# A change to a kernel

A Trainium2 kernel in raw Bass. Each change is traced through the code before it is run; then its result is given, and at the end why.

## The inputs

From the reference program:

~~~python
D_MODEL = 1024
BATCH = 1
SEQ = 256
DEPTH = 2
CHUNK = 64
N_MEM = 256
N_BRANCH = 5
BRANCH_WIDTH = D_MODEL // 2
N_HEADS = 4
HEAD_DIM = BRANCH_WIDTH // N_HEADS
SB_BLOCK = 128
GMLP_BLOCK = 128
GM_GROUPS = 4
CONV_WIDTH = 4
ROPE_BASE = 10000.0
EPS = 1e-6
_first_inputs = first_inputs
_narrow_inputs = first_inputs
XA_HEADS = 4
XA_HD = D_MODEL // XA_HEADS
W_A = D_MODEL
H_A = 8
HD_A = W_A // H_A
CONV_A = 4
C_RG = 8.0
W_B = D_MODEL // 2
POOL_WINDOWS = (2, 4, 8, 16)
G_B = len(POOL_WINDOWS)
HD_B = W_B // G_B
IN_AB = 2 * W_A + W_B
OUT_AB = W_A + W_B
CONV_C = 31
D_FF = 3 * D_MODEL
CONV_F = 3
N_EVEN = (DEPTH + 1) // 2
N_ODD = DEPTH // 2
_drawn_inputs = setup_inputs
def setup_inputs(seed=0):
    out = dict(first_inputs(seed))
    for name, value in second_inputs(seed + 1).items():
        if name != "x":
            out[name + "_2"] = value
    return out
def setup_inputs(seed=0):
    import zlib
    import numpy as np
    out = dict(_drawn_inputs(seed))
    spreads = {}
    factors = {'ab_norm_2': 6.898,
     'a_conv_b_2': 4.79,
     'a_gate_x_b_2': 8.0,
     'a_gate_a_b_2': 8.0,
     'b_group_b_2': 8.0,
     'c_norm_2': 25.709,
     'c_b_pw1_2': 47.451,
     'c_dw_b_2': 36.162,
     'c_ln_g_2': 33.012,
     'c_ln_b_2': 64.0,
     'c_b_pw2_2': 52.904,
     'xa_norm_2': 8.0,
     'xa_mem_norm_2': 8.0,
     'f_norm_2': 4.029,
     'f_dw_b_2': 8.0,
     'final_norm_2': 7.738}
    for name, (base, spread) in spreads.items():
        noise = np.random.default_rng([zlib.crc32(name.encode()), seed]).standard_normal(out[name].shape)
        drawn = base * np.exp(spread * noise) if base else spread * noise
        out[name] = jnp.asarray(drawn.astype(out[name].dtype))
    for name, factor in factors.items():
        out[name] = (out[name] * factor).astype(out[name].dtype)
    return out
~~~

## The kernel

This version passes the check below. Parts that the changes do not touch are left out, as marked.

~~~python
import concourse.bass as bass
import numpy as np
from concourse import mybir
from contextlib import ExitStack
F32 = mybir.dt.float32
F32R = mybir.dt.float32r
I32 = mybir.dt.int32
ACT = mybir.ActivationFunctionType
ALU = mybir.AluOpType
AX = mybir.AxisListType
P = 128
S, D = 256, 1024
# ... lines 13 to 15 left out
H, HD = 4, P
EPS = 1e-6
# ... lines 18 to 23 left out
TRI = 3 * P
# ... lines 25 to 32 left out
C_ID, C_TRI, C_LKM, C_NB, C_MLN, C_GMM = 0, 128, 256, 640, 1024, 1152
C_DEC, C_INV, C_ONE = 1280, 2304, 2368
# ... lines 35 to 40 left out
    for at, inner, valid, other in ((C_LKM, -1.0, 0.0, -1.0), (C_NB, 0.0, -BIG, 0.0)):
# ... lines 42 to 48 left out
        at = C_DEC + 2 * P * h
# ... lines 50 to 75 left out
    def at(self, name, stage=None):
        return self.known[stage or self.stage, name] if self.known else 1
# ... lines 78 to 83 left out
def build(nc, A, out, known):
    kn = known or [None] * 4
    now = [None]
    PC, SC, VC, GC = (Count(kn[i], now) for i in range(4))
    ctx = ExitStack()
    with ctx:
        def sb(name, shape, dt=F32):
            return ctx.enter_context(nc.sbuf_tensor(name, shape, dt))
        def sem(name):
            return ctx.enter_context(nc.semaphore(name))
        xs = sb("x_tokens", [P, NT, D])
        h_hi = sb("h_hi", [P, KD, S], F32R)
        h_lo = sb("h_lo", [P, KD, S], F32R)
        memT = sb("mem_features", [P, KD, S])
        with nc.sbuf_tensor("weights_lo", [P, RAW, 1024], F32R) as low_of_raw:
            w_lo = low_of_raw
        raw = sb("weights_raw", [P, RAW, 1024])
        w_hi = sb("weights_hi", [P, SPLIT, 1024], F32R)
        with nc.sbuf_tensor("arena_parts", [P, 24, 1024], F32R) as parts_of_arena:
            arr = parts_of_arena
        arena = sb("arena", [P, 24, 1024])
        with nc.sbuf_tensor("constants_parts", [P, C_ALL], F32R) as parts_of_constants:
            mask_r = parts_of_constants[:, C_MLN:C_MLN + P]
        cst = sb("constants_sb", [P, C_ALL])
        wsT = sb("spatial_weights", [P, 4, P])
        with nc.sbuf_tensor("ident_parts", [P, P], F32R) as over_rows:
            ident_r = over_rows
        rows = sb("vector_rows", [P, P])
        rows2 = sb("vector_rows_2", [P, 6 * P])
        cols = sb("vector_columns", [P, 104])
        cols2 = sb("vector_columns_2", [P, 616])
        brow = sb("row_vectors", [P, 2048])
        trig = sb("cos_sin", [P, 2, NT, 64])
        pos_i = sb("positions_int", [P, NT], I32)
# ... lines 118 to 128 stand in the diff
        hi_done, lo_done = sem("hi_done"), sem("lo_done")
        ident_in, const_in, x0_in, x1_in, mem_in = (sem(n) for n in ("ident_in", "const_in", "x0_in", "x1_in", "mem_in"))
        gain_in, pos_in, bif_in, rows_in, rows2_in, mem2_in = (sem(n) for n in ("gain_in", "pos_in", "bif_in", "rows_in", "rows2_in", "mem2_in"))
        brow_in, win_in, out_done = (sem(n) for n in ("brow_in", "win_in", "out_done"))
        def sec(i, n=1):
            return arena[:, i:i + n, :].rearrange("p a n -> p (a n)")
        def tok(i):
            return arena[:, i, :].rearrange("p (t n) -> p t n", t=NT)
# ... lines 137 to 140 left out
        def featr(i, n=1):
            return arr[:, i:i + n, :].rearrange("p a (j s) -> p (a j) s", s=S)
        def rows_of(i, n=2):
            return sec(i, n).rearrange("p (t n) -> p t n", t=NT)
        def con(at, n=P):
# ... lines 146 to 150 left out
        ident, ones = con(C_ID), con(C_ONE)
# ... lines 152 to 172 left out
        for l in range(DEPTH):
            ORDER[f"L{l}"] = ((pick("cols", 0) if l == 0 else two("mk")) + four("hT") + (pick("cols", 1) if l == 0 else []) + two("sbq", "sbk") + pick("mlif", 0)
# ... lines 175 to 180 left out
            ORDER[f"X{l}"] = (pick("v", 2, 3) + four("hT", "q") + pick("s", 0, 1) + pick("p", 0, 1) + pick("s", 2, 3) + pick("oT", 0, 1)
                              + pick("p", 2, 3) + pick("o", 0, 1) + pick("oT", 2, 3) + pick("o", 2, 3))
            ORDER[f"F{l}"] = ((pick("k", 0, 1) if l == 0 else []) + four("hT", "o")
                              + [g for j in range(6) for g in two(f"g{j}", f"u{j}")])
        ORDER["AB"] = (pick("k", 0, 1) + four("hT") + two("pu") + four("rec") + pick("k", 2, 3) + two("pl")
                       + four("ga", "gx", "gate") + pick("v", 0, 1) + four("o"))
        ORDER["C"] = (pick("k", 2, 3) + four("hT") + pick("cb", 0) + pick("ca", 0) + pick("y", 0) + pick("cb", 1) + pick("ca", 1)
# ... lines 188 to 192 left out
        for stage in ("L0", "L1", "AB", "X0", "F0", "C", "X1", "F1"):
            for name, i in ORDER[stage]:
# ... lines 195 to 197 left out
                else:
                    own = range(BANKS)
                    if stage[0] == "F":
                        own = [4 + i] if name in ("o", "k") or (stage, name) == ("F1", "hT") else range(4)
                    b = min((b for b in own if b not in held), key=lambda b: touched[b])
                    BEFORE[stage, name, i] = last.get(b)
                    if name in HELD.values() or (stage[0] == "X" and name == "v") or (stage, name) == ("C", "y"):
                        held.add(b)
# ... lines 206 to 315 left out
        def splitter(C, emit):
# ... lines 317 to 320 left out
            def for_tile(name, i, stage=None):
                n, u = PC.split_at((name, i), stage), PC.unit_at((name, i), stage)
# ... lines 323 to 325 left out
            def past(name, i, more, stage=None):
                if known:
                    up_to(PC.split_at((name, i), stage) + more)
# ... lines 329 to 331 left out
        def _(sp):
# ... lines 333 to 335 left out
            for n, (split, src) in enumerate(UNITS):
# ... lines 337 to 339 left out
                if n >= RAW:
                    sp.wait_ge(pe_done, PC.at(n - RAW, "unit"))
# ... lines 342 to 346 left out
                else:
                    sp.dma_start(dst, src).then_inc(raw_full[r], 16)
            sp.wait_ge(vec_done, VC.at("final0", "end"))
            sp.dma_start(out[0][0:P, :], rows_of(0)[:, 0, :]).then_inc(out_done, 16)
            sp.wait_ge(act_done, SC.at("half", "end"))
            sp.dma_start(out[0][P:S, 0:W], rows_of(0)[:, 1, 0:W]).then_inc(out_done, 16)
            sp.wait_ge(vec_done, VC.at("final1", "end"))
            sp.dma_start(out[0][P:S, W:D], rows_of(0)[:, 1, W:D]).then_inc(out_done, 16)
            sp.wait_ge(out_done, 48)
# ... lines 356 to 362 stand in the diff
            for l in range(DEPTH):
                for src, r0, n in ((A["norm_pre"][l].rearrange(r128, c=P), 0, 8),
                                   (A["mem_norm"][l].rearrange(r128, c=P), 8, 8),
                                   (A["conv_q"][l].rearrange("k (r c) -> (k r) c", c=P), 16, 16),
                                   (A["conv_k"][l].rearrange("k (r c) -> (k r) c", c=P), 32, 16),
                                   (A["gm_bs"][l], 48, 4)):
                    pool.dma_start(rows[52 * l + r0:52 * l + r0 + n, :], src).then_inc(rows_in, 16)
            for n, name in enumerate(("b_igate", "b_fgate")):
# ... lines 371 to 376 left out
            def layer_rows(l):
                for name, o, n in (("norm_post", 0, D), ("gm_ln_g", D, W), ("gm_ln_b", D + W, W)):
                    pool.dma_start(brow[:, o:o + n], A[name][l].rearrange("(a n) -> a n", a=1).to_broadcast([P, n]))\
# ... lines 380 to 408 left out
                assert at == 120
            pool.wait_ge(pe_done, PC.at(("cols", 0), "L0"))
            for dst, src in todo:
                pool.dma_start(dst, src).then_inc(rows2_in, 16)
            assert len(todo) * 16 == ROWS2
            for l in range(DEPTH):
                GC.enter(f"L{l}")
                if l:
                    pool.wait_ge(pe_done, PC.at(("up4", 3), "L0"))
# ... lines 418 to 423 stand in the diff
            pool.dma_start(sec(17), A["windows"]).then_inc(win_in, 16)
            pool.wait_ge(vec_done, VC.at("res", "L1"))
            pool.dma_start(brow[:, 0:D], A["c_b_pw2_2"].to_broadcast([P, D])).then_inc(brow_in, 16)
            def diagonals(ft, ds):
                for d in ds:
                    c = COL_C + 48 + 8 * (30 - d) + ft
                    ins = nc.gpsimd.tensor_scalar(diag(ft, d), ident, cols2[:, c:c + 1], 1.0, ALU.mult, ALU.mult)
                ins.then_inc(pool_done, GC(f"diag{ft}{ds[0]}"))
            pool.dma_start(brow[:, D:2 * D], A["final_norm_2"].rearrange("(a d) -> a d", a=1).to_broadcast([P, D]))\
                .then_inc(brow_in, 16)
            GC.enter("C")
            pool.wait_ge(pe_done, PC.at(("oT", 3), "X0"))
            diagonals(5, range(31))
            diagonals(7, range(16))
            pool.wait_ge(pe_done, PC.at(("o", 3), "F0"))
            diagonals(6, range(31))
            pool.wait_ge(pe_done, PC.at(("hT", 3)))
# ... lines 441 to 445 left out
            for d in range(1, 31):
                c = COL_C + 48 + 8 * (30 - d) + ft
                nc.gpsimd.tensor_scalar(tap[:, d:S], feat(2, 2)[:, ft, 0:S - d], cols2[:, c:c + 1], 1.0, ALU.mult, ALU.mult)\
                    .then_inc(pool_done, GC())
                pool.wait_ge(pool_done, GC.n)
                nc.gpsimd.tensor_tensor(yp[:, d:S], yp[:, d:S], tap[:, d:S], ALU.add)\
                    .then_inc(pool_done, GC(*([f"dw{ft}"] if d == 30 else [])))
                pool.wait_ge(pool_done, GC.n)
            pool.wait_ge(brow_in, 8 * 16)
            pool.wait_ge(vec_done, VC.at("xn1"))
            for t in range(NT):
                nc.gpsimd.tensor_tensor(xs[:, t, :], xs[:, t, :], brow[:, 0:D], ALU.add).then_inc(pool_done, GC(f"bias{t}"))
        @block.scalar
        def _(act):
            def link(ins, *names):
                ins.then_inc(act_done, SC(*names))
                act.wait_ge(act_done, SC.n)
            def emit(q, n):
                act.wait_ge(raw_full[n % RAW], 16 * (n // RAW + 1))
                if q >= SPLIT:
                    act.wait_ge(pe_done, PC.at(SPLITS[q - SPLIT], "unit"))
# ... lines 467 to 472 left out
            def filled(name, i=0, more=None):
# ... lines 474 to 477 left out
                act.wait_ge(pe_done, PC.at((name, i)))
# ... lines 479 to 518 left out
            def gains(col, c):
                for i in range(4):
                    b = halves(filled("hT", i, 2))
                    for j in range(2):
                        k = 2 * i + j
                        link(nc.scalar.activation(h_hi[:, k, :], b[:, j, :], ACT.Copy, scale=c[:, col + k:col + k + 1]),
                             *(["hT%d" % i] if j else []))
# ... lines 526 to 533 left out
            def layer(l):
                SC.enter(f"L{l}")
                if l == 0:
                    act.wait_ge(pool_done, GC.at("eps"))
# ... lines 538 to 560 left out
                link(nc.scalar.activation(gr[:, 1, :], gr[:, 0, :], ACT.Abs))
                link(nc.scalar.activation(gr[:, 1, :], gr[:, 1, :], ACT.Exp, scale=-1.0))
                link(nc.scalar.activation(gr[:, 1, :], gr[:, 1, :], ACT.Ln, bias=1.0), "mlf.ln")
# ... lines 564 to 596 left out
                for h in range(H):
                    e = sbr[:, h * TRI:(h + 1) * TRI]
                    b = filled("sbs", h)
                    link(nc.scalar.activation(e, b[:, 0:TRI], ACT.Abs))
# ... lines 601 to 612 left out
                for h in range(H):
                    e = sbr[:, h * TRI:(h + 1) * TRI]
# ... lines 615 to 626 left out
                for h in range(H):
                    b = filled("mld", h)
                    o = h * TRI
                    link(nc.scalar.activation(mlr[:, o:o + S], b[:, 0:S], ACT.Exp, bias=st[:, 3, h:h + 1]))
                    link(nc.scalar.activation(mlr[:, o + S:o + TRI], b[:, S:TRI], ACT.Exp, bias=st[:, 3, H + h:H + h + 1]),
# ... lines 632 to 651 left out
                def head_norm(name):
                    log_exp_table()
                    act.wait_ge(vec_done, after_vec(name + ".cen"))
                    act.wait_ge(pool_done, GC.at("mloz"))
# ... lines 656 to 686 left out
                def gates(b):
# ... lines 688 to 692 left out
                    elif b == 0:
                        act.wait_ge(pool_done, GC.at("mloz"))
# ... lines 695 to 878 left out
        def _(dve):
            def link(ins, *names):
                ins.then_inc(vec_done, VC(*names))
                dve.wait_ge(vec_done, VC.n)
            tt, ts, stt = nc.vector.tensor_tensor, nc.vector.tensor_scalar, nc.vector.scalar_tensor_tensor
            def emit(q, n):
                dve.wait_ge(hi_done, q + 1)
                w = width(n)
                if w < W:
                    tt(spread(w_lo[:, n % RAW, W:2 * W]), gate_columns(n), spread(w_hi[:, q % SPLIT, 0:W]).bitcast(F32), ALU.subtract)\
                        .then_inc(lo_done, 1)
                    return
                tt(w_lo[:, n % RAW, 0:w], raw[:, n % RAW, 0:w], w_hi[:, q % SPLIT, 0:w].bitcast(F32), ALU.subtract)\
                    .then_inc(lo_done, 1)
            up_to, for_tile, past = splitter(VC, emit)
            def filled(name, i=0, more=None):
# ... lines 895 to 898 left out
                dve.wait_ge(pe_done, PC.at((name, i)))
# ... lines 900 to 903 left out
            def base(name, t, stage=None):
                dve.wait_ge(act_done, after_act(f"{name}.ss0{t}", stage))
                link(ts(st[:, 9, t:t + 1], st[:, 8, 2 * t:2 * t + 1], 1.0 / D, EPS, ALU.mult, ALU.add), f"{'next' if stage else name}.base{t}")
# ... lines 907 to 915 left out
            def low_part(col, c):
                for i in range(4):
                    b = halves(filled("hT", i, 2))
                    dve.wait_ge(act_done, after_act("hT%d" % i))
                    for j in range(2):
                        k = 2 * i + j
                        link(stt(h_lo[:, k, :], b[:, j, :], c[:, col + k:col + k + 1], h_hi[:, k, :].bitcast(F32),
                                 ALU.mult, ALU.subtract), *([("free", "hT", i), "h_lo%d" % i] if j else []))
            def mem_low(dst, col, c):
                for k in range(KD):
                    dve.wait_ge(act_done, after_act(f"n_hi{k}"))
                    link(stt(dst[1][:, k, :], memT[:, k, :], c[:, col + k:col + k + 1], dst[0][:, k, :].bitcast(F32),
                             ALU.mult, ALU.subtract), *([f"n_lo{k // 2}"] if k % 2 else []))
            def low_of_bank(name, i, hi, lo, waits, *marks):
                b = halves(filled(name, i))
                dve.wait_ge(act_done, after_act(waits))
                link(tt(lo, b, hi.bitcast(F32), ALU.subtract), ("free", name, i), *marks)
            xn = rows_of(22)
            cosv, sinv = (trig[:, a].unsqueeze(2).to_broadcast([P, NT, H, 64]) for a in range(2))
            def angles():
# ... lines 936 to 943 left out
                link(ts(n, ang, float(1 / (2 * np.pi)), MAGIC, ALU.mult, ALU.add))
                link(ts(n, n, MAGIC, None, ALU.subtract))
# ... lines 946 to 949 left out
                link(stt(r, n, -c1_, ang, ALU.mult, ALU.add))
                link(stt(r, n, -c2_, r, ALU.mult, ALU.add))
                link(stt(r, n, -c3_, r, ALU.mult, ALU.add))
# ... lines 953 to 955 left out
                link(ts(r, r, float(np.pi / 2), None, ALU.add))
                link(ts(n, r, float(np.pi), float(-2 * np.pi), ALU.is_gt, ALU.mult))
                link(tt(r, r, n, ALU.add))
                link(ts(cs[:, 0], r, PI, -PI, ALU.min, ALU.max), "trig.in")
            def residual(then):
                for n, t in pieces("X"):
# ... lines 962 to 968 left out
                    link(tt(xv, b[:, :], xv, ALU.add), ("free", "o", 2 * n + t), f"res{n}{t}")
            def layer(l):
# ... lines 971 to 973 left out
                b = filled("mlif")
                dve.wait_ge(bif_in, 4 * 16)
                link(ts(gr[:, 0, :], b[32:32 + H, 0:S], bif[32:32 + H, l:l + 1], None, ALU.add), "mlf")
                link(ts(gr[:, 2, :], b[0:H, 0:S], bif[0:H, l:l + 1], None, ALU.add), ("free", "mlif", 0))
                dve.wait_ge(act_done, after_act("mlf.ln"))
                link(stt(gr[:, 0, :], gr[:, 0, :], 0.0, gr[:, 1, :], ALU.min, ALU.subtract))
                link(ts(gr[:, 1, :], gr[:, 0, :], 0.0, 1.0, ALU.mult, ALU.add))
                link(nc.vector.tensor_tensor_scan(gr[:, 3, :], gr[:, 1, :], gr[:, 0, :], 0.0, ALU.mult, ALU.add))
                link(tt(gr[:, 2, :], gr[:, 2, :], gr[:, 3, :], ALU.subtract))
# ... lines 983 to 994 stand in the diff
                    angles()
                else:
                    lc = cols2[:, COL_AB + 64:COL_AB + 72]
                    link(ts(lam[:, 1, :], lc, -1.0, 0.0, ALU.mult, ALU.max))
                    dve.wait_ge(act_done, after_act("lam.ln"))
                    link(tt(lam[:, 1, :], lam[:, 1, :], lam[:, 0, :], ALU.add))
                    link(ts(lam[:, 2, :], lam[:, 1, :], -8.0, None, ALU.mult))
                    link(ts(lam[:, 3, :], lam[:, 1, :], 8.0, None, ALU.mult), "lam")
                if l == 0:
                    hi, lo = M_HL["L0"]
                    for i in range(4):
                        b = halves(filled("memT", i))
                        for j in range(2):
                            k = 2 * i + j
                            dve.wait_ge(act_done, after_act(f"m_hi{k | 1}"))
                            link(stt(lo[:, k, :], b[:, j, :], cols[:, 8 + k:9 + k], hi[:, k, :].bitcast(F32),
                                     ALU.mult, ALU.subtract), *([("free", "memT", i), f"m_lo{i}"] if j else []))
                sbr = sec(13, 2)
                for h in range(H):
                    e = sbr[:, h * TRI:(h + 1) * TRI]
                    b = bank(VC, "sbs", h)
                    dve.wait_ge(act_done, after_act(f"sbln{h}"))
                    link(stt(e, b[:, 0:TRI], 0.0, e, ALU.max, ALU.add))
                    link(tt(e, e, con(C_LKM, TRI), ALU.mult), f"sblk{h}")
                def conv(n, name, s):
                    for i in range(2):
                        b = halves(filled(name, i))
                        for j in range(2):
                            ft = 2 * i + j
                            dve.wait_ge(act_done, after_act(f"{name}.tap{ft | 1}"))
                            for d in range(1, 4):
# ... lines 1026 to 1030 left out
                                link(stt(y, b[:, j, 0:S - d], cols[:, c:c + 1], y, ALU.mult, ALU.add), *marks)
                conv(0, "mlq", 11)
                conv(1, "mlk", 12)
                for h in range(H):
                    e = sbr[:, h * TRI:(h + 1) * TRI]
                    b = filled("sbw", h)
                    link(stt(e, b[:, 0:TRI], 0.0, con(C_NB, TRI), ALU.min, ALU.add), f"sblog{h}", ("free", "sbw", h))
# ... lines 1038 to 1042 left out
                for h in range(H):
                    e = mlr[:, h * TRI:(h + 1) * TRI]
                    b = filled("mls", h)
                    dve.wait_ge(act_done, after_act(f"mld{h}"))
                    link(stt(e, b[:, 0:TRI], HD ** -0.5, e, ALU.mult, ALU.mult), f"mlsc{h}", ("free", "mls", h))
                def rotary(name, s, d):
# ... lines 1049 to 1052 left out
                    for t in range(NT):
                        link(tt(t1[:, t], x2[:, t], sinv[:, t], ALU.mult))
                        link(tt(y1[:, t], x1[:, t], cosv[:, t], ALU.mult))
                        link(tt(y1[:, t], y1[:, t], t1[:, t], ALU.subtract))
                        link(tt(t2[:, t], x2[:, t], cosv[:, t], ALU.mult))
                        link(tt(y2[:, t], x1[:, t], sinv[:, t], ALU.mult))
                        link(tt(y2[:, t], y2[:, t], t2[:, t], ALU.add), *([name + "r"] if t else []))
# ... lines 1060 to 1065 left out
                def head_norm(name, gate):
                    hb = sec(22).rearrange("p (g n) -> p g n", g=8)
                    link(nc.vector.tensor_reduce(st[:, 6, :], hb, AX.X, ALU.add))
                    link(ts(st[:, 6, :], st[:, 6, :], 1.0 / HD, None, ALU.mult))
                    link(tt(hb, hb, st[:, 6, :].unsqueeze(2).to_broadcast([P, 8, HD]), ALU.subtract), name + ".cen")
                    dve.wait_ge(act_done, after_act(name + ".sq"))
                    link(nc.vector.tensor_reduce(st[:, 6, :], sec(9).rearrange("p (g n) -> p g n", g=8), AX.X, ALU.add))
                    link(ts(st[:, 0, :], st[:, 6, :], 1.0 / HD, EPS, ALU.mult, ALU.add), name + ".ms")
                    dve.wait_ge(act_done, after_act(name + ".rstd"))
                    link(tt(hb, hb, st[:, 1, :].unsqueeze(2).to_broadcast([P, 8, HD]), ALU.mult))
                    link(tt(sec(gate), sec(gate), sec(22), ALU.mult), name + ".y")
                for i in range(4):
                    b = summed(filled("mly", i))[:, :, 0:HD]
                    t, h = i // 2, i % 2 * 2
                    link(tt(tok4(22)[:, t, h:h + 2], b, st[:, 2, 2 * i:2 * i + 2].unsqueeze(2).to_broadcast([P, 2, HD]), ALU.mult),
                         ("free", "mly", i))
                dve.wait_ge(pool_done, GC.at("mloz"))
# ... lines 1083 to 1087 left out
                for t in range(NT):
                    link(ts(st[:, 0, t:t + 1], st[:, 7, 2 * t + 1:2 * t + 2], EPS, None, ALU.add), *(["gm.ms"] if t else []))
                for h in range(H):
                    e = sbr[:, h * TRI:(h + 1) * TRI]
# ... lines 1092 to 1094 left out
                    link(tt(e[:, S:TRI], b[:, S:TRI], dec[:, 0:P], ALU.mult), f"rtsc{h}", ("free", "rts", h))
                dve.wait_ge(act_done, after_act("gm.rstd"))
                for t in range(NT):
                    link(ts(tok(20)[:, t, :], tok(20)[:, t, :], st[:, 7, 2 * t:2 * t + 1], st[:, 1, t:t + 1], ALU.subtract, ALU.mult))
                dve.wait_ge(brow_in, (l + 1) * 48)
                for o, op in ((D, ALU.mult), (D + W, ALU.add)):
                    for t in range(NT):
                        link(tt(tok(20)[:, t, :], tok(20)[:, t, :], brow[:, o:o + W], op), *(["gmln"] if t and op == ALU.add else []))
                b = quarters(filled("wsT"))
                link(tt(wsT[:, :, :], b, con(C_GMM).unsqueeze(1).to_broadcast([P, 4, P]), ALU.mult), "wsT", ("free", "wsT", 0))
# ... lines 1105 to 1109 left out
                for t in range(NT):
                    b = filled("gmy", t)
                    for g in range(4):
                        v = tok4(19)[:, t, g, :]
                        c = 52 * l + 48 + g
                        link(stt(v, b[:, g * P:(g + 1) * P], cols[:, c:c + 1], v, ALU.add, ALU.mult),
# ... lines 1116 to 1132 left out
                def merge(b, tiles=(0, 1, 2, 3)):
                    g = rows_of(8 if b % 2 == 0 else 19)
                    for i in tiles:
# ... lines 1136 to 1142 left out
                        else:
                            link(tt(gv, u[:, :], gv, ALU.mult), ("free", f"up{b}", i))
                            link(tt(mv, mv, gv, ALU.add), *marks)
# ... lines 1146 to 1178 left out
                for t in range(NT):
                    dve.wait_ge(act_done, after_act(f"post.rstd{t}"))
                    for n in range(2):
# ... lines 1182 to 1185 left out
                        link(stt(xs[:, t, at], o[:, t, at], st[:, 1, t:t + 1], xs[:, t, at], ALU.mult, ALU.add), f"res{n}{t}",
# ... lines 1187 to 1195 left out
            for d in range(4):
                w = 2 ** d
                dst = feat(13 + d % 2)
                link(tt(dst[:, d:4, w:S], src[:, d:4, w:S], src[:, d:4, 0:S - w], ALU.add))
# ... lines 1200 to 1202 left out
                link(tt(feat(16)[:, d, :], feat(16)[:, d, :], feat(12)[:, d, :], ALU.subtract), *(["pm"] if d == 3 else []))
                src = dst
            for i in range(4):
                b = halves(filled("rec", i))
                for j in range(2):
                    ft = 2 * i + j
                    dve.wait_ge(act_done, after_act(f"rec.tap{ft | 1}"))
                    for d in range(1, 4):
                        c = COL_AB + 8 + 8 * (3 - d) + ft
                        y = feat(2, 2)[:, ft, d:S]
                        link(stt(y, b[:, j, 0:S - d], cols2[:, c:c + 1], y, ALU.mult, ALU.add),
                             *([("free", "rec", i), f"xr{i}"] if d == 3 and j == 1 else []))
            for i in range(2):
                b = halves(filled("pl", i))
                for j in range(2):
                    g = 2 * i + j
                    link(ts(feat(12)[:, g, :], b[:, j, :], cols2[:, COL_AB + 72 + g:COL_AB + 73 + g],
                            cols2[:, COL_AB + 76 + g:COL_AB + 77 + g], ALU.add, ALU.mult),
                         *([("free", "pl", i)] if j else []))
            link(nc.vector.tensor_copy(YB_HL[0], feat(12)))
            link(tt(YB_HL[1], feat(12), YB_HL[0].bitcast(F32), ALU.subtract), "yb_lo")
# ... lines 1224 to 1226 left out
            for n in range(2):
                dve.wait_ge(act_done, after_act(f"a{n}"))
                link(tt(sec(2 + n), sec(16 + n), sec(16 + n), ALU.mult))
                link(stt(sec(10 + n), sec(2 + n), 1.0, sec(10 + n), ALU.add, ALU.mult), f"mult2{n}")
            for n in range(2):
                dve.wait_ge(act_done, after_act(f"mult{n}"))
                link(tt(sec(8 + n), sec(8 + n), sec(10 + n), ALU.mult))
                for k in range(4 * n, 4 * n + 4):
                    link(nc.vector.tensor_tensor_scan(feat(10, 2)[:, k, :], feat(16, 2)[:, k, :], feat(8, 2)[:, k, :], 0.0,
                                                      ALU.mult, ALU.add))
# ... lines 1237 to 1239 left out
            for n in range(2):
                dve.wait_ge(act_done, after_act(f"ya{n}hi"))
                link(tt(h_lo[:, 4 * n:4 * n + 4, :], feat(10 + n), h_hi[:, 4 * n:4 * n + 4, :].bitcast(F32), ALU.subtract), f"ya{n}lo")
# ... lines 1243 to 1268 left out
            def ffn(l):
# ... lines 1270 to 1273 left out
                for j in range(6):
# ... lines 1275 to 1291 left out
                    link(tt(F_HL[j % 2][1], c, F_HL[j % 2][0].bitcast(F32), ALU.subtract), f"h{j}lo")
# ... lines 1293 to 1298 left out
            def glu(i):
                b = halves(filled("ca", i))
                dve.wait_ge(act_done, after_act(f"cb{i}"))
                for j in range(2):
                    ft = 2 * i + j
                    link(stt(feat(2, 2)[:, ft, :], b[:, j, :], cols2[:, COL_C + 8 + ft:COL_C + 9 + ft], feat(0, 2)[:, ft, :],
                             ALU.add, ALU.mult), f"glu{ft}", *([("free", "ca", i)] if j else []))
            w0 = COL_C + 48
            y = feat(16, 2)
            def taps(i, between):
                acc = halves(bank(VC, "y", i))
                dve.wait_ge(act_done, after_act(f"tap{CONV_DVE[i][1]}"))
                for d in range(1, 31):
                    between(d)
                    for j, ft in enumerate(CONV_DVE[i]):
                        c = w0 + 8 * (30 - d) + ft
                        dst = y[:, ft, d:S] if d == 30 else acc[:, j, d:S]
                        stt(dst, feat(2, 2)[:, ft, 0:S - d], cols2[:, c:c + 1], acc[:, j, d:S], ALU.mult, ALU.add)\
# ... lines 1317 to 1324 left out
            def shared_tap(d):
                if d == KEPT:
                    dve.wait_ge(pe_done, PC.at(("cv", SHARED)))
                c = w0 + 8 * (30 - d) + SHARED
                b = bank(VC, "cv", SHARED)
                stt(b[:, d:S], feat(2, 2)[:, SHARED, 0:S - d], cols2[:, c:c + 1], b[:, d:S], ALU.mult, ALU.add)\
# ... lines 1331 to 1345 left out
            bc = row.unsqueeze(1).to_broadcast([P, 2, S])
            dve.wait_ge(act_done, after_act(f"cv{SHARED}"))
            dve.wait_ge(pool_done, GC.at(f"dw{CONV_POOL}"))
            for u in range(4):
                at = slice(2 * u, 2 * u + 2)
                link(tt(feat(8, 2)[:, at, :], y[:, at, :], bc, ALU.subtract), f"cen{u}")
            b = filled("var", 0)
            link(ts(row, b[:, 0:S], 1.0 / D, EPS, ALU.mult, ALU.add), ("free", "var", 0), "var")
# ... lines 1354 to 1357 left out
            for u in range(4):
# ... lines 1359 to 1361 left out
                link(tt(h_lo[:, at, :], feat(10, 2)[:, at, :], h_hi[:, at, :].bitcast(F32), ALU.subtract), f"c_lo{u}")
            dve.wait_ge(pool_done, GC.at("bias1"))
# ... lines 1364 to 1372 left out
        def _(pe):
            mm = nc.tensor.matmul
            at = [0]
            ALL = (0, 1, 2, 3)
            def begin(name, i=0):
                before = BEFORE[PC.stage, name, i]
# ... lines 1379 to 1387 left out
                return bank(PC, name, i)
            def end(ins, name, i=0):
                ins.then_inc(pe_done, PC((name, i)))
            def unit(k, m):
                n = at[0]
                at[0] += 1
                PC.unit = at[0]
# ... lines 1395 to 1400 left out
                PC.split += 1
# ... lines 1402 to 1407 left out
            def used(ins, *names):
                ins.then_inc(pe_done, PC(*names))
                PC.marks["unit", at[0] - 1] = PC.n
            def passes(w, src):
                return (w[0], src[0]), (w[1], src[0]), (w[0], src[1])
            def proj_T(name, i0=0, src=H_HL, us=ALL, first=True, last=True, ready=None):
                bs = [begin(name, i0 + t) if first else bank(PC, name, i0 + t) for t in range(NT)]
                for u in us:
# ... lines 1416 to 1418 left out
                    for t in range(NT):
                        for kk in range(2):
                            for n, (wp, sp_) in enumerate(passes(w, src)):
                                ins = mm(bs[t][:, :], sp_[:, 2 * u + kk, t * P:(t + 1) * P], wp[:, kk, :],
# ... lines 1423 to 1427 left out
            def proj_F(name, i0=0, src=H_HL, us=ALL, first=True, last=True, ready=None):
                bs = [halves(begin(name, i0 + i) if first else bank(PC, name, i0 + i)) for i in range(2)]
                for u in us:
# ... lines 1431 to 1433 left out
                    for f in range(4):
                        i, j = divmod(f, 2)
                        for kk in range(2):
                            for n, (wp, sp_) in enumerate(passes(w, src)):
                                ins = mm(bs[i][:, j, :], wp[:, kk, f * P:(f + 1) * P], sp_[:, 2 * u + kk, :],
                                         start=first and u == us[0] and kk == 0 and n == 0 and j == 0,
                                         stop=last and u == us[-1] and kk == 1 and n == 2, skip_group_check=True)
# ... lines 1441 to 1443 left out
            def turn(name, i, src):
                b = halves(begin(name, i))
                for j in range(2):
                    for t in range(NT):
                        ins = nc.tensor.transpose(b[:, j, t * P:(t + 1) * P], src[:, t, (2 * i + j) * P:(2 * i + j + 1) * P], ident)
                end(ins, name, i)
            def norm_T():
                bs = [halves(begin("hT", i)) for i in range(4)]
                for t in range(NT):
                    pe.wait_ge(vec_done, VC.at(f"xn{t}"))
                    for i in range(4):
                        for j in range(2):
                            k = 2 * i + j
                            ins = nc.tensor.transpose(bs[i][:, j, t * P:(t + 1) * P], rows_of(22)[:, t, k * P:(k + 1) * P], ident)
                        if t:
                            end(ins, "hT", i)
            def scores(name, h, q, k):
                b = begin(name, h)
                mm(b[:, 0:S], k[:, h, 0:P], q[:, h, :], start=True, stop=True)
                end(mm(b[:, S:TRI], k[:, h, P:S], q[:, h, P:S], start=False, stop=True, skip_group_check=True), name, h)
            def mix(name, t, w, v):
                b = begin(name, t)
                for h in range(H):
                    o = h * TRI
                    y = b[:, h * HD:(h + 1) * HD]
                    if t == 0:
                        ins = mm(y, w[:, o:o + P], v[:, 0, h * HD:(h + 1) * HD], start=True, stop=True)
                    else:
                        mm(y, w[:, o + P:o + S], v[:, 0, h * HD:(h + 1) * HD], start=True, stop=False)
                        ins = mm(y, w[:, o + S:o + TRI], v[:, 1, h * HD:(h + 1) * HD], start=False, stop=True)
                end(ins, name, t)
            def layer(l):
                PC.enter(f"L{l}")
                if l == 0:
# ... lines 1478 to 1480 left out
                    end(nc.tensor.transpose(b[:, 0:8], rows2[0:8, 0:P], ident[0:8, 0:8]), "cols")
# ... lines 1482 to 1485 left out
                if l == 0:
                    pe.wait_ge(rows_in, 10 * 16)
                    b = begin("cols", 1)
                    end(nc.tensor.transpose(b[:, 0:104], rows[0:104, :], ident[0:104, 0:104]), "cols", 1)
# ... lines 1490 to 1495 left out
                for k in range(KD):
                    for n, (wp, sp_) in enumerate(passes(w, H_HL)):
                        ins = mm(b[0:32 + H, 0:S], wp[:, k, 0:32 + H], sp_[:, k, :],
# ... lines 1499 to 1514 left out
                for h in range(H):
                    pe.wait_ge(vec_done, VC.at(f"sblk{h}"))
                    b = bank(PC, "sbw", h)
                    e = sbr[:, h * TRI:(h + 1) * TRI]
                    mm(b[:, 0:S], con(C_TRI), e[:, 0:S], start=False, stop=False, skip_group_check=True)
                    mm(b[:, P:S], ones, e[:, S:TRI], start=False, stop=False, skip_group_check=True)
                    end(mm(b[:, S:TRI], con(C_TRI), e[:, S:TRI], start=False, stop=True, skip_group_check=True), "sbw", h)
                proj_T("mlv")
                if l == 0:
                    proj_F("mk", src=M_HL["L0"], ready="m_lo%d")
                pe.wait_ge(vec_done, VC.at("mlrows"))
                b = begin("mle")
                for n, r in enumerate((3, 2)):
                    for t in range(NT):
                        c = 8 * n + 4 * t
                        ins = nc.tensor.transpose(b[:, c:c + H], gr[0:H, r, t * P:(t + 1) * P], ident[0:H, 0:H])
                end(ins, "mle")
# ... lines 1532 to 1541 stand in the diff
                pe.wait_ge(act_done, SC.at("sbw3"))
                for t in range(NT):
                    mix("sby", t, sbr, tok(2))
                proj_T("mlo")
                proj_T("mlz")
                if l == 0:
                    proj_T("mv", src=M_HL["L0"])
                    pe.wait_ge(rows2_in, ROWS2)
                    for i, tiles in enumerate(([(0, 80, 0), (1, 48, COL_C), (2, 124, COL_C + 48), (3, 124, COL_C + 172),
                                                (4, 120, COL_F[0])], [(5, 120, 0)])):
                        b = begin("cols2", i)
                        for t_, n, c in tiles:
                            ins = nc.tensor.transpose(b[:, c:c + n], rows2[0:n, t_ * P:(t_ + 1) * P], ident[0:n, 0:n])
# ... lines 1555 to 1562 left out
                for i in range(4):
                    t, b = i // 2, summed(begin("mly", i))
                    for j in range(2):
                        h = i % 2 * 2 + j
                        o = h * TRI
                        if t == 0:
                            ins = mm(b[:, j, :], mlr[:, o:o + P], values_one(0)[:, h, :], start=True, stop=True)
                        else:
                            mm(b[:, j, :], mlr[:, o + P:o + S], values_one(0)[:, h, :], start=True, stop=False)
                            ins = mm(b[:, j, :], mlr[:, o + S:o + TRI], values_one(1)[:, h, :], start=False, stop=True)
# ... lines 1573 to 1587 left out
                for g in range(4):
                    ins = nc.tensor.transpose(b[:, g, :], w[:, g, :], ident)
# ... lines 1590 to 1597 left out
                for t in range(NT):
                    b = quarters(begin("gmy", t))
                    for g in range(4):
                        ins = mm(b[:, g, :], wsT[:, g, :], tok4(20)[:, t, g, :], start=True, stop=True)
                    end(ins, "gmy", t)
                pe.wait_ge(act_done, SC.at("xaq1"))
                for h in range(H):
                    b = halves(begin("xas", h))
                    for t in range(NT):
                        ins = mm(b[:, t, :], feat(2)[:, h, t * P:(t + 1) * P], feat(4)[:, h, :], start=True, stop=True)
# ... lines 1608 to 1623 left out
                for h in range(H):
                    pe.wait_ge(act_done, SC.at(f"xae{h}"))
                    b = halves(begin("xap", h))
                    for m in range(2):
                        for t in range(NT):
                            o = h * 512 + t * S + m * P
                            ins = nc.tensor.transpose(b[:, m, t * P:(t + 1) * P], sec(15, 2)[:, o:o + P], ident)
# ... lines 1631 to 1633 left out
                for t in range(NT):
                    b = begin("xay", t)
                    for h in range(H):
                        for m in range(2):
                            o = h * 512 + m * S + t * P
                            ins = mm(b[:, h * HD:(h + 1) * HD], sec(13, 2)[:, o:o + P], tok(5)[:, m, h * HD:(h + 1) * HD],
# ... lines 1640 to 1658 left out
            PC.enter("AB")
# ... lines 1660 to 1669 left out
            for i in range(2):
                b = halves(begin("pl", i))
                for j in range(2):
                    ins = mm(b[:, j, :], w[:, 2 * i + j, :], feat(16)[:, 2 * i + j, :], start=True, stop=True)
# ... lines 1674 to 1676 left out
            for name in ("ga", "gx"):
                w = unit(8, P)
                for i in range(4):
                    pe.wait_ge(vec_done, VC.at(f"xr{i}"))
                    b = halves(begin(name, i))
                    for j in range(2):
                        ins = mm(b[:, j, :], w[:, 2 * i + j, :], feat(2, 2)[:, 2 * i + j, :], start=True, stop=True)
# ... lines 1684 to 1695 left out
            def cross(l):
                PC.enter(f"X{l}")
# ... lines 1698 to 1702 left out
                def logits(h):
                    b = halves(begin("s", h))
                    for t in range(NT):
                        for d in range(2):
                            ins = mm(b[:, t, :], q[:, 2 * h + d, t * P:(t + 1) * P], k[:, 2 * h + d, :], start=d == 0, stop=d == 1)
                    end(ins, "s", h)
                def p_T(h):
                    pe.wait_ge(vec_done, VC.at(f"pn{h}"))
                    b = halves(begin("p", h))
                    for m in range(2):
                        for t in range(NT):
                            o = h * 512 + t * S + m * P
                            ins = nc.tensor.transpose(b[:, m, t * P:(t + 1) * P], sec(2, 2)[:, o:o + P], ident)
                    end(ins, "p", h)
                def values(h):
                    pe.wait_ge(act_done, SC.at(f"pT{h}"))
                    b = halves(begin("oT", h))
                    for d in range(2):
                        for m in range(2):
                            c = h * 256 + d * P
                            ins = mm(b[:, d, :], v[:, m, c:c + P], sec(8, 2)[:, h * 512 + m * S:h * 512 + (m + 1) * S],
# ... lines 1724 to 1747 left out
            def ffn(l):
                PC.enter(f"F{l}")
# ... lines 1750 to 1766 left out
            PC.enter("C")
# ... lines 1768 to 1770 left out
            def proj_Q(name, q, ready=None):
                b = halves(begin(name, q))
                for u in range(2):
                    w = unit(4, S)
                    for j in range(2):
                        for kk in range(4):
                            if ready and j == 0 and kk % 2 == 0:
                                pe.wait_ge(vec_done, VC.at(ready % (2 * u + kk // 2)))
                            for n, (wp, sp_) in enumerate(passes(w, H_HL)):
                                ins = mm(b[:, j, :], wp[:, kk, j * P:(j + 1) * P], sp_[:, 4 * u + kk, :],
                                         start=u == 0 and kk == 0 and n == 0 and j == 0, stop=u == 1 and kk == 3 and n == 2,
                                         skip_group_check=True)
                    used(ins, *([(name, q)] if u else []))
            mean = []
            def mu(*tiles):
                for k in tiles:
# ... lines 1787 to 1790 left out
                    elif k == CONV_POOL:
                        pe.wait_ge(pool_done, GC.at(f"dw{k}"))
# ... lines 1793 to 1800 left out
            for ft in CONV_PE:
                taps = KEPT if ft == SHARED else 31
                pe.wait_ge(pool_done, GC.at("diag716" if ft == SHARED else f"diag{ft}0"))
                pe.wait_ge(vec_done, VC.at(f"glu{ft}"))
                b = begin("cv", ft)
                for d in range(taps):
                    ins = mm(b[:, d:S], diag(ft, d), feat(2, 2)[:, ft, 0:S - d], start=d == 0, stop=d == taps - 1,
                             skip_group_check=True)
# ... lines 1809 to 1841 left out
    known, before = None, ()
    while known != before:
        before = known
# ... lines 1845 to 1852 left out
~~~

## The check

Each version is built for the chip and then run in the instruction-level simulator with its race detector on. The run must end, and the outputs must be finite and agree with the reference within bounds. A version can fail by a data race, a semaphore race, a deadlock, NaN or inf, wrong values, a read of memory that it has not written, or a refusal by the build. The simulator fills memory that was never written with NaN and refuses most reads of bytes that still belong to an earlier tile. The race detector takes semaphore waits and drains, with what follows from them, as order. Queue order serves between TensorE's matmuls and transposes, except in the row-tile case below; on another engine it does not order a compute instruction's write after an earlier compute instruction's read, whatever the distance. It also counts as data races, when nothing orders them, two engines on one PSUM bank and 32-partition quadrant, reads included; two matmuls from different row tiles of one tiling mode into one bank and quadrant; and two Pool instructions in which different Q7 cores both read or both write the same 16 partitions, the cores being counted from each operand's start partition. A wait on an engine's compute instruction covers its earlier compute instructions. Most reads of SBUF or PSUM bytes last written under another tensor's name are refused, padding included.

## Change 1, to the kernel above

~~~diff
--- before.py
+++ after.py
@@ -118,11 +118,12 @@
         pos_f = sb("positions_float", [P, NT])
         bif = sb("gate_biases", [32 + H, DEPTH])
         gr = arena[0:H, 23, :].rearrange("p (r s) -> p r s", s=S)
-        gr_hl = arr[0:H, 22, 0:2 * S].rearrange("p (r s) -> p r s", s=S)
+        stab = arr[:, 22, 0:S]
+        pair_r = sb("pair_parts", [P, 8], F32R)
         st = sb("statistics", [P, 16, 8])
         bst = sb("bn_statistics", [P, 8])
         lam = sb("lambda_columns", [P, 4, 8])
-        epsc = sb("eps_column", [P, 1])
+        epsc = st[:, 10, 0:1]
         ps = [ctx.enter_context(nc.psum_tensor(f"bank{i}", [P, 512], F32)) for i in range(BANKS)]
         pe_done, act_done, vec_done, pool_done = (sem(n) for n in ("pe_done", "act_done", "vec_done", "pool_done"))
         raw_full = [sem(f"raw{i}_full") for i in range(RAW)]
@@ -356,7 +357,7 @@
         @block.gpsimd
         def _(pool):
             GC.enter("L0")
-            nc.gpsimd.memset(epsc[:, :], EPS).then_inc(pool_done, GC("eps"))
+            nc.gpsimd.memset(epsc, EPS).then_inc(pool_done, GC("eps"))
             r128 = "(r c) -> r c"
             gain_rows = A["norm_pre"][0].rearrange(r128, c=P)
             pool.dma_start(rows2[0:8, 0:P], gain_rows).then_inc(gain_in, 16)
@@ -418,6 +419,8 @@
                     pool.dma_start(arena[:, 17:19, :], A["mem_2"][0].rearrange("(t p) d -> p t d", p=P)).then_inc(mem2_in, 16)
                     pool.wait_ge(vec_done, VC.at("res", "L0"))
                     layer_rows(1)
+                pool.wait_ge(pe_done, PC.at(("hT", 3)))
+                nc.gpsimd.memset(stab, 0.0).then_inc(pool_done, GC("stab0"))
                 pool.wait_ge(act_done, SC.at("mlz"))
                 nc.gpsimd.tensor_tensor(sec(10), sec(10), sec(9), ALU.mult).then_inc(pool_done, GC("mloz"))
             pool.wait_ge(pe_done, PC.at(("up4", 3), "L1"))
@@ -983,12 +986,14 @@
                 link(nc.vector.tensor_tensor_scan(gr[:, 1, :], gr[:, 2, :], gr[:, 2, :], 0.0, ALU.max, ALU.max))
                 link(ts(gr[:, 0, :], gr[:, 1, :], -1.0, None, ALU.mult))
                 link(tt(gr[:, 3, :], gr[:, 0, :], gr[:, 3, :], ALU.subtract), "mlrows")
-                link(nc.vector.tensor_copy(gr_hl[:, 0, :], gr[:, 0, :]))
+                dve.wait_ge(pool_done, GC.at("stab0"))
+                link(nc.vector.tensor_copy(stab[0:H, :], gr[:, 0, :]))
                 if l == 0:
                     dve.wait_ge(const_in, 16)
                     link(nc.vector.tensor_copy(ident_r[:, :], ident))
                     link(nc.vector.tensor_copy(mask_r, con(C_MLN)))
-                link(tt(gr_hl[:, 1, :], gr[:, 0, :], gr_hl[:, 0, :].bitcast(F32), ALU.subtract), "mlstab")
+                    link(tt(pair_r[:, 0:H], ident[:, 0:H], ident[:, 32:32 + H], ALU.add))
+                link(tt(stab[32:32 + H, :], gr[:, 0, :], stab[0:H, :].bitcast(F32), ALU.subtract), "mlstab")
                 m = rows_of(17 if l else 6)
                 whole_norm(m, m, "mem", "mem.n")
                 if l == 0:
@@ -1532,10 +1537,9 @@
                 pe.wait_ge(vec_done, VC.at("mlstab"))
                 for h in range(H):
                     b = begin("mld", h)
-                    sel = ident_r[0:H, h:h + 1].to_broadcast([H, P])
-                    for n in range(2):
-                        mm(b[:, 0:S], sel, gr_hl[:, n, :], start=n == 0, stop=False, skip_group_check=True)
-                        mm(b[:, S:TRI], sel, gr_hl[:, n, P:S], start=False, stop=False, skip_group_check=True)
+                    sel = pair_r[:, h:h + 1].to_broadcast([P, P])
+                    mm(b[:, 0:S], sel, stab, start=True, stop=False, skip_group_check=True)
+                    mm(b[:, S:TRI], sel, stab[:, P:S], start=False, stop=False, skip_group_check=True)
                     diagonals = b[:, :].rearrange("p (c s) -> p c s", c=2)[:, :, 0:P]
                     end(mm(diagonals, ident_r[:, :], mask_r.unsqueeze(1).to_broadcast([P, 2, P]), start=False, stop=True,
                            skip_group_check=True), "mld", h)
~~~

### Trace

**Step 1. The hunks.**
- Declarations: `gr_hl` (4 partitions, section 22, columns 0:512) becomes `stab = arr[:, 22, 0:S]` (128 partitions, columns 0:256). `pair_r` [P, 8] F32R is new. `epsc` moves from its own tensor to `st[:, 10, 0:1]`.
- Pool start: the eps memset takes the new access pattern.
- Pool layer loop: a wait on pe_done at `("hT", 3)` is added, then a memset of `stab` marked `stab0`.
- DVE: a wait on `stab0`, high part into `stab[0:4]`, `pair_r` built when l == 0, low part into `stab[32:36]`.
- PE: per head, four K=4 matmuls become two K=128 matmuls, in the `mld` banks.

**Step 2. Shapes and space.** `st` is [P, 16, 8], so `st[:, 10, 0:1]` is [P, 1], in bounds, and usable as the same kind of per-partition column. `pair_r` costs 32 bytes per partition and the old `epsc` cost 4 or one padded unit, so growth is 28 bytes at most. RAW, SPLIT and C_ALL are left out, so no total can be formed.

**Step 3. Is row 10 of `st` free?** Printed uses are rows 0, 1, 2, 3, 6, 7, 8 and 9: `st[:, 3, h:h + 1]`, `st[:, 3, H + h:...]`, `st[:, 9, t:t + 1]`, `st[:, 8, 2 * t:...]`, `st[:, 7, ...]`, `st[:, 6, :]`. None reaches row 10. Lines that could use rows 4, 5 or 10 to 15 are left out. The ACT side, `act.wait_ge(pool_done, GC.at("eps"))`, still waits for the memset, whose mark is the first Pool increment.

**Step 4. Can the Pool memset overwrite xn too early?** Section 22 columns 0:256 hold part of `rows_of(22)[:, 0, :]`. `norm_T` transposes t=0 for all i, then t=1, and marks `hT` i only after t=1. Mark `("hT", 3)` is attached to the last transpose, and the Trainium skill says matmuls complete in program order. So every PE read of xn is finished when `pool.wait_ge(pe_done, PC.at(("hT", 3)))` passes. PE itself waited on `xn0` and `xn1`, so the DVE writes are ordered before it as well.

For l=1, the earlier readers of `stab`, the L0 `mld` matmuls, precede L1's hT on PE. The L0 head norms' ACT square read is waited for by DVE at `name + ".sq"`, before DVE's later xn writes. These chain into the same wait.

**Step 5. Which stage does the new PC.at name?** `GC.enter(f"L{l}")` runs at the head of the loop, and the Counts share `now`. Pool already uses the unstaged form after `GC.enter("C")` with `("hT", 3)`, and `SC.at("mlz")` in this loop. The body of `enter` is left out, but the shared `now` fits this use. L0 and L1 each have four hT entries in ORDER.

**Step 6. Does a cycle appear?** L0: Pool passes `("cols", 0)`, issues DMAs, then waits for hT3. PE reaches hT3 from xn and free banks; nothing printed there needs `stab0`. DVE waits on `stab0` after `mlrows`, and `mlrows` needs `mlif`, which follows hT on PE. Thus hT3, memset, `stab0`, `mlstab`, `mld`. L1: Pool first passes `("up4", 3)` of L0 and `res` of L0, both finished before DVE enters L1, then hT3 of L1. `mloz` now sits behind the memset, yet its `mlz` input comes later than hT3 in any case. No cycle in the printed lines.

**Step 7. Is pool_done still counted well?** Only Pool instructions raise it by one each. In L0 eps is 1 and `stab0` is 2, `mloz` 3. The counts are re-resolved by the `known != before` loop, so inserted increments shift later thresholds. The three Pool operands start at partition 0, so the Q7 cores map to the same 16 partitions each.

**Step 8. DVE order.** `dve.wait_ge(pool_done, GC.at("stab0"))` precedes the copy into `stab[0:4]`, closing write against write. Each link waits for its own increment, so `tt(stab[32:36], gr[:, 0, :], stab[0:4])` reads a landed high part. Both inputs start at partition 0, so the two-quadrant hazard of the Trainium skill's VectorE page does not arise. The output starts at 32. Row shift between quadrants is also used by `ts(gr[:, 0, :], b[32:32 + H, 0:S], ...)`, in the opposite direction, and 32 is a quadrant start. `pair_r` reads `ident[:, 0:4]` and `ident[:, 32:36]`, bytes within those read just before by the `ident_r` copy, after `const_in`.

**Step 9. Names.** `stab` is written under `arr` by Pool and DVE and read under `arr` by PE. Every one of its 128 partitions and 256 columns is written by the memset. `pair_r` columns 0:4 are written; PE reads column h for h = 0..3 only. Columns 4:8 stay unread. Later, `tok4(22)[:, t, h:h + 2]` with i = 0..3 covers t = 0, 1 and all four heads, so section 22 is written again under `arena` before head_norm reads it. Those DVE writes wait on `mly`, later than `mld` on PE.

**Step 10. The matmul values.** `pair_r[p, h]` is 1 at p = h and p = 32 + h. With h=0: rows 0 and 32, giving hi[0] + lo[0] on all 128 output rows. h=2: rows 2 and 34. h=3: rows 3 and 35. Elsewhere stationary zeros meet memset zeros or, in the remaining rows of 0:4 and 32:36, the other heads' values, which are finite if `gr` is, so no NaN product. Contraction 128 matches on both operands, both F32R.

**Step 11. PSUM bits.** The first matmul, start=True, clears the bank and writes columns 0:256. The second, start=False, writes 256:384 where bits are clear, so it overwrites. `diagonals` addresses 0:128 and 256:384, both set, and adds the mask. Reading `stab[:, P:S]` for 256:384 gives the second query tile, as the old `gr_hl[:, n, P:S]` did. All three matmuls now use all rows, so no row-tile mixture exists within the bank.

**Step 12. Could something else use section 22 between hT3 and the old write?** The old buffer occupied 4 partitions and was written late; the memset covers 128 and lands early. `gr` lies in section 23. `m` is sections 17 or 6 onward, and `sbr` is 13. `whole_norm` and `angles()` follow `mlstab` on DVE. A scratch write by ACT in left-out lines cannot be excluded, but no printed line has one. An unseen scratch after `mlstab` on full partitions would already have struck the old rows 0:4; that argument does not cover the earlier window.

**Step 13. Is the F32R memset on Pool legal?** It writes SBUF, a 4-byte dtype, with value zero, exactly representable. The Trainium skill lists memset for GPSIMD and names no dtype bar; the builder's check is not visible.

**Step 14. Weighing.** No printed line yields a fault. The riskiest access is the early 128-partition memset over xn, closed by the wait on `("hT", 3)`; the remaining doubts are unseen uses of `st` row 10 and section 22, and the dtype of the memset. The forecast is that the version passes.

Verdict before the run: it passes the check (chance of passing: 77 in 100).

### Result

The version was refused by the build.

~~~text
AssertionError: memset: ap has dtype dt.float32r, which MEMSET cannot write (the compiler back end fails NEFF generation with NCC_IXCG864, an ISA check); memset a float32 bitcast of the access pattern instead, ap.bitcast(dt.float32), which fills it with the constant's float32 bits (a float32r matmul truncates the low 12 mantissa bits of whatever the tile holds)
  line 1854, in kernel: known = build(nc, A, out, known)
  line 357, in build: @block.gpsimd
  line 423, in _: nc.gpsimd.memset(stab, 0.0).then_inc(pool_done, GC("stab0"))
~~~

## Trying a fix

Step 13 raised this doubt and dismissed it. `stab` is a slice of `arr`, a view of `arena_parts` declared F32R, so the added memset has a float32r output that MEMSET cannot write. A repair must zero the same bytes through a float32 bitcast; the other printed memset writes `st`, which is F32.

~~~diff
--- before.py
+++ after.py
@@ -421,5 +421,5 @@
                     layer_rows(1)
                 pool.wait_ge(pe_done, PC.at(("hT", 3)))
-                nc.gpsimd.memset(stab, 0.0).then_inc(pool_done, GC("stab0"))
+                nc.gpsimd.memset(stab.bitcast(F32), 0.0).then_inc(pool_done, GC("stab0"))
                 pool.wait_ge(act_done, SC.at("mlz"))
                 nc.gpsimd.tensor_tensor(sec(10), sec(10), sec(9), ALU.mult).then_inc(pool_done, GC("mloz"))
~~~

The bitcast keeps the tensor, the bytes and the `stab0` increment, and zero has the same bits in both dtypes, so the refusal should go without moving a count or adding space. The refusal stopped the build at this line, so later faults may still show: likely places are an unseen use of section 22 after `hT`, or of row 10 of `st`. The printed waits order the memset between the transposes and the DVE copy, which favours a pass. Chance of passing: 82 in 100.

The patched version passed the check.

The run confirms that the build accepts the bitcast memset and that the check passes; the patched version was not run on a chip. The patch cures the refused operand, keeps the whole change and adds no wait. No later fault appeared at the places the forecast called likely. "Dismissed it" is too strong: Step 14 still listed "the dtype of the memset" among its doubts. "Must" is too strong as well: the bitcast is the form that the message names, but the printed code also writes float32r tensors with `tensor_copy`.

## Why change 1 failed

The rule that decides the case comes from the build's message: MEMSET cannot write a float32r access pattern, and a float32 bitcast of it is the accepted form. Before the change no zero fill was needed. `gr_hl` spanned only the 4 partitions that the K=4 matmuls read, and a `tensor_copy` and a `tt` wrote all of it. Widening the contraction to 128 partitions brought in the memset. Zero is all zero bits in either dtype, so the matmuls read the intended zeros.

On a chip. The build refuses this version, so no program exists and nothing reaches a chip.

The trace in hindsight. Step 13 asked the right question, "Is the F32R memset on Pool legal?", and let it pass. It relied on the 4-byte size and on zero being representable, but neither settles whether an instruction may write a dtype. Step 14 kept the dtype as a doubt and still forecast a pass. Its sentence "No printed line yields a fault" is false: the memset line of the diff is the one refused.

The printed code gave a warning. The only other printed memset, on `epsc`, writes an F32 tensor, and the printed float32r writes go through computing or copying instructions. The memset was the one new instruction kind on such an output.

Step 7 also gave `stab0` the value 2 and `mloz` the value 3 in L0. Those numbers assume that no Pool increment stands in the omitted lines, which the printed code does not show. Its conclusion, that thresholds are resolved again by the `known != before` loop, does not need them.

To carry over. When a change adds a memset, trace the target's dtype back through its view to the tensor's declaration: the builder refuses a float32r memset, whatever the constant, and accepts one through a float32 bitcast of the same access pattern, which stores the constant's float32 bits.
